# A change to a kernel

A Trainium2 kernel in Tile. Each change is traced through the code before it is run; then its result is given, and at the end why.

## The inputs

From the reference program:

~~~python
D_MODEL = 1024
BATCH = 1
SEQ = 512
DEPTH = 2
A_HEADS = 8
A_HEAD_DIM = 64
A_WIDTH = A_HEADS * A_HEAD_DIM
A_DECAY_LORA = 64
A_ICLR_LORA = 64
A_GATE_LORA = 128
A_GN_EPS = 64e-5
A_SIZES = (A_WIDTH, A_WIDTH, A_WIDTH, A_DECAY_LORA, A_ICLR_LORA, A_GATE_LORA)
A_COLS = sum(A_SIZES)
B_HEADS = 4
B_KEY_DIM = 64
B_VAL_DIM = 128
B_KEY_WIDTH = B_HEADS * B_KEY_DIM
B_VAL_WIDTH = B_HEADS * B_VAL_DIM
B_GATE_LORA = 16
B_GATE_TAU = 16.0
B_CHUNK = 64
B_NORM_EPS = 1e-5
B_SIZES = (B_KEY_WIDTH, B_KEY_WIDTH, B_VAL_WIDTH, B_VAL_WIDTH, B_GATE_LORA)
B_COLS = sum(B_SIZES)
EVEN_COLS = A_COLS + B_COLS
EVEN_OUT = A_WIDTH + B_VAL_WIDTH
C_HEADS = 8
C_HEAD_DIM = 128
C_WIDTH = C_HEADS * C_HEAD_DIM
C_IDX_HEADS = 4
C_IDX_DIM = 64
C_INDEX_TOPK = 256
C_QBLOCK = 128
C_SIZES = (C_WIDTH, C_HEAD_DIM, C_HEAD_DIM, C_IDX_HEADS * C_IDX_DIM, C_IDX_DIM, C_IDX_HEADS)
ODD_COLS = sum(C_SIZES)
ROPE_THETA = 10000.0
N_EXPERTS = 16
N_GROUPS = 4
TOP_K = 2
D_EXPERT = 256
LN_EPS = 1e-5
~~~

The reference program's inputs, by name, type and shape:

~~~text
x: float32 [1, 512, 1024]
w_in_even: float32 [1, 1024, 3344]
a_mu: float32 [1, 1792]
a_w0: float32 [1, 512]
a_w2: float32 [1, 64, 512]
a_a0: float32 [1, 512]
a_a2: float32 [1, 64, 512]
a_g2: float32 [1, 128, 512]
a_kk_scale: float32 [1, 512]
a_ka_scale: float32 [1, 512]
a_r_k: float32 [1, 8, 64]
a_gn_g: float32 [1, 512]
a_gn_b: float32 [1, 512]
b_gate_w2: float32 [1, 16, 256]
b_gate_b: float32 [1, 256]
b_norm_g: float32 [1, 512]
w_out_even: float32 [1, 1024, 1024]
w_in_odd: float32 [1, 1024, 1604]
c_ik_ln_g: float32 [1, 64]
c_ik_ln_b: float32 [1, 64]
w_out_odd: float32 [1, 1024, 1024]
ln1_g: float32 [2, 1024]
ln1_b: float32 [2, 1024]
ln2_g: float32 [2, 1024]
ln2_b: float32 [2, 1024]
router_w: float32 [1024, 16]
router_bias: float32 [16]
exp_w_gate: float32 [2, 16, 1024, 256]
exp_w_up: float32 [2, 16, 1024, 256]
exp_w_down: float32 [2, 16, 256, 1024]
~~~

## The kernel

This version passes the check below. Parts that the changes do not touch are left out, as marked.

~~~python
import math
from contextlib import ExitStack
import numpy as np
import concourse.bass as bass
import concourse.tile as tile
from concourse import mybir
from concourse._compat import with_exitstack
F32 = mybir.dt.float32
F32R = mybir.dt.float32r
I32 = mybir.dt.int32
BF16 = mybir.dt.bfloat16
AF = mybir.ActivationFunctionType
ALU = mybir.AluOpType
AX = mybir.AxisListType
PSUM = bass.MemoryType.PSUM
DRAM = bass.MemoryType.DRAM
P = 128
T = 512
# ... lines 19 to 29 stand in the diff
LN_EPS = 1e-5
PC_MU, PC_W0, PC_A0, PC_KK, PC_KA, PC_RK, PC_GNG, PC_GNB, PC_GB, PC_NG = 0, 14, 18, 22, 26, 30, 34, 38, 42, 44
NPRM = 48
# ... lines 33 to 38 left out
def split_hi_lo(nc, hi, lo, src):
    return (nc.scalar.copy(hi, src),
            nc.vector.tensor_tensor(lo, src, hi.bitcast(F32), op=ALU.subtract))
# ... lines 42 to 44 left out
    nc.tensor.matmul(out, al, bh, start=False, stop=stop)
def layer0_mixers(tc, k, I, dbg):
    nc = tc.nc
# ... lines 48 to 55 stand in the diff
        NV1, NV2, NSM, NSV, NCH = 13, 4, 3, 2, 1
        prm = cst.tile([P, NPRM], F32, name="prm")
        nc.sync.dma_start(prm, I["prm"])
# ... lines 59 to 62 left out
        xh = xp.tile([P, KC, T], F32R, name="xh", tag="xh")
        xl = xp.tile([P, KC, T], F32R, name="xl", tag="xl")
        first = k.w.get(I["w0"][0], cut=2)
        for c in range(KC):
            xr = vp.tile([P, T], F32, name="xr", tag="v", bufs=NV1)
            nc.sync.dma_start(xr, I["xT"][c * P:(c + 1) * P, :])
            split_hi_lo(nc, xh[:, c], xl[:, c], xr)
        def proj_cm(blk, ncol=P):
            wh, wl = (z[:, 0:KC * ncol].rearrange("p (k c) -> p k c", k=KC)
                      for z in (k.w.get(I["w0x"] if ncol < P else I["w0"][blk], KC * ncol) if blk else first))
            o = ps.tile([P, T], F32, name="pj", tag="pj", bufs=2)
            for c in range(KC):
                mm3(nc, o[:ncol], wh[:, c, :ncol], wl[:, c, :ncol], xh[:, c], xl[:, c], c == 0, c == KC - 1)
            return o
        def shifted(blk, dst):
            o = proj_cm(blk)
            tmp = pm.tile([P, T + 1], F32, name="shtmp", tag="shtmp")
            nc.gpsimd.memset(tmp[:, 0:1], 0.0)
            nc.scalar.activation(tmp[:, 1:T + 1], o, AF.Copy, scale=col(PC_MU, blk))
            nc.vector.scalar_tensor_tensor(dst, o, mcol(PC_MU, blk), tmp[:, 0:T], op0=ALU.mult, op1=ALU.add)
        xwa = pm.tile([P, T], F32, name="xwa", tag="xwa", bufs=1)
        shifted(0, xwa)
        xg = pm.tile([P, T], F32, name="xg", tag="xg", bufs=1)
        shifted(1, xg)
        if dbg:
            dbg("pm_xwa", xwa); dbg("pm_xg", xg)
# ... lines 89 to 96 left out
        rst = cload("c_rst", [P, T])
# ... lines 98 to 105 left out
        nc.scalar.activation(xg, xg, AF.Sigmoid)
        V = lambda name: vp.tile([P, T], F32, name=name, tag="v", bufs=NV1)
        V2 = lambda name: v2p.tile([P, T], F32, name=name, tag="v2", bufs=NV2)
        SM = lambda name, shape=(P, T): ps.tile(list(shape), F32, name=name, tag="sm", bufs=NSM)
        SV = lambda name, shape=(P, T): ps.tile(list(shape), F32, name=name, tag="sv", bufs=NSV)
        tt, stt, ts = nc.vector.tensor_tensor, nc.vector.scalar_tensor_tensor, nc.vector.tensor_scalar
# ... lines 112 to 118 left out
        def spread(small, n, V=V, SM=SM, eng=nc.gpsimd):
            w = V("sprd").rearrange("p (i e d) -> p i e d", i=NT, e=n)
            eng.tensor_copy(w, small.unsqueeze(3).to_broadcast([P, NT, n, P // n]))
            o = SM("sp")
            for i in range(NT):
# ... lines 124 to 129 stand in the diff
            nc.scalar.activation(sg, zp, AF.Sigmoid, bias=col(PC_W0, p))
            ap_ = SM("ap")
            mm(ap_, wa2[64:128, p * P:(p + 1) * P], xwa[64:128], start=True, stop=True)
# ... lines 133 to 148 left out
            pp = rp.tile([P, 8, 65], F32, name="pp", tag="pp")
# ... lines 150 to 156 left out
            ar = rp.tile([P, NT, 2, P], F32, name="ar", tag="ar")
# ... lines 158 to 184 left out
            AQ = rp.tile([P, 8, 256], F32, name="AQ", tag="AQ")
            R = rp.tile([P, NT, 2, P], F32, name="R", tag="R")
            TK = rp.tile([P, NT, 3, P], F32, name="TK", tag="TK")
# ... lines 188 to 242 left out
        def rwkv_solve(d):
            p, AQ, R, TK, xbd, ar, pp, yks, bon = (d[n] for n in ("p", "AQ", "R", "TK", "xbd", "ar", "pp", "yks", "bon"))
            U = sp.tile([P, NT, 2, P], F32, name="U", tag="U")
            for e in range(2):
# ... lines 247 to 259 left out
                z2 = SV("z2", (P, NT, P))
# ... lines 261 to 298 left out
            yp = SV("yp")
# ... lines 300 to 396 left out
        def gla_out():
# ... lines 398 to 404 left out
            for h in range(4):
# ... lines 406 to 413 left out
                if dbg:
                    dbg(f"yb{h}", k.y[:, 4 + h])
        st = [None] * 4
        for tok in L0_ORDER.split():
            if tok[0] == "p":
                st[int(tok[1])] = rwkv_pair(int(tok[1]))
            elif tok[0] == "s":
                rwkv_solve(st[int(tok[1])])
            elif tok[0] == "h":
                gla_heads(int(tok[1]))
            elif tok == "v":
                gla_v()
            elif tok == "c":
                k.constants(V)
            elif tok == "w":
                es2.close()
# ... lines 430 to 432 left out
def behind(tc, a, b, wait=False):
    c, r = mybir.DependencyClass, mybir.DependencyReason
    info = mybir.DependencyInfo(c.Sync, r.DATA) if wait else mybir.DependencyInfo(c.NoSync, r.DATA)
# ... lines 436 to 454 stand in the diff
            if self.flight and len(self.loads) >= self.flight:
                behind(self.tc, ld, self.loads[-self.flight], wait=True)
            self.loads.append(ld)
# ... lines 458 to 464 stand in the diff
    v = pool.tile(shape, F32, name=tag + "v", tag=tag + "v")
    nc.vector.tensor_scalar(v, src, scale, eps, op0=ALU.mult, op1=ALU.add)
# ... lines 467 to 479 left out
    for hf in range(2):
# ... lines 481 to 490 left out
def ln_root(nc, sm, mv, v, y, _=None):
# ... lines 492 to 496 left out
def out_proj_ln(tc, k, L, sm, hp, proj, g, b, order):
    nc = tc.nc
    gw, gs, bw = k.gw[L]
    stt = nc.vector.scalar_tensor_tensor
    B, R, HT, LG = {}, {}, {}, {}
# ... lines 502 to 506 left out
    def turn(i, hf):
        if hf == 0:
            HT[i] = hp.tile([P, KC, P], F32, name="hT", tag="hT")
        tp = k.ps.tile([P, 4, P], F32, name="htp", tag="sm", bufs=3)
        for c in range(4):
            cc = hf * 4 + c
            nc.tensor.transpose(tp[:, c], k.h[:, i, cc * P:(cc + 1) * P], k.ident)
        k.turned = nc.scalar.copy(HT[i][:, hf * 4:hf * 4 + 4], tp)
# ... lines 515 to 520 left out
        R[i] = ln_root(nc, sm, *m)
# ... lines 522 to 524 left out
        k.late = [nc.scalar.activation(t, k.eps, AF.Sigmoid)]
# ... lines 526 to 541 left out
    def rest():
# ... lines 543 to 555 left out
        def late():
# ... lines 557 to 559 left out
    before = None
    for i, hf in order:
# ... lines 562 to 587 left out
    for L in range(2):
# ... lines 589 to 597 left out
def route(nc, k, rp, sm, hp, lg, rest, dbg=None):
    tt, stt, ts = nc.vector.tensor_tensor, nc.vector.scalar_tensor_tensor, nc.vector.tensor_scalar
    R = lambda name, *sh, dt=F32: sm.tile([P] + list(sh), dt, name=name, bufs=1)
    K = lambda name, *sh, dt=F32: k.rp.tile([P] + list(sh), dt, name=name, tag=name)
# ... lines 602 to 607 left out
    pr = R("rpr", 16, 6)
# ... lines 609 to 611 left out
    gs = R("rgs", NT, 4)
    nc.vector.tensor_reduce(gs.rearrange("p i g -> p (i g)"), pr, axis=AX.X, op=ALU.max)
    gm, ing = R("rgm", NT, 1), R("ring", NT, 4)
    nc.vector.tensor_reduce(gm, gs, axis=AX.X, op=ALU.max)
    tt(ing, gs, gm.to_broadcast([P, NT, 4]), op=ALU.is_equal)
    tt(ing, ing, k.desc[:, None, 12:16].to_broadcast([P, NT, 4]), op=ALU.mult)
    nc.vector.tensor_reduce(gm, ing, axis=AX.X, op=ALU.max)
    tt(ing, ing, gm.to_broadcast([P, NT, 4]), op=ALU.not_equal)
    selm = R("rselm", NT, 16)
# ... lines 621 to 623 left out
    m8, r2, r1 = R("rm8", NT, 8), R("rr2", NT, 16), R("rr1", NT, 16)
# ... lines 625 to 629 left out
    M = R("rM", NT, 16, dt=BF16)
    ts(M, r2, BIG, None, op0=ALU.is_equal)
    cum = k.ps.tile([P, NT + 1, 16], F32, name="cum", tag="ch", bufs=1)
    for i in range(NT + 1):
        for j in range(min(i + 1, NT)):
            nc.tensor.matmul(cum[:, i], k.tri if j == i else k.ones, M[:, j], start=j == 0, stop=j == min(i, NT - 1))
# ... lines 636 to 639 left out
    OH = R("roh", 2, NT, 16)
    ts(OH[:, 0], r1, BIG, None, op0=ALU.is_equal)
    stt(OH[:, 1], r2, BIG, OH[:, 0], op0=ALU.is_equal, op1=ALU.subtract)
    L = K("rL", 2, NT, 3, 16, dt=F32R)
    tt(L[:, :, :, 0], OH, k.tok1.unsqueeze(3).to_broadcast([P, 2, NT, 16]), op=ALU.mult)
# ... lines 645 to 651 stand in the diff
    def lists(a, b):
        for n in range(8):
            nc.tensor.matmul(lst[:, a:b].rearrange("p a e -> p (a e)"), E[:, n // NT, n % NT],
                             L[:, n // NT, n % NT, a:b].rearrange("p a e -> p (a e)"), start=n == 0, stop=n == 7)
    lists(0, 1)
    tgt = K("rtgt", 16, dt=I32)
    ts(tgt, lst[:, 0], 1024.0, None, op0=ALU.add)
    gv, den, gf = R("rgv", 2, NT, 1), R("rden", NT, 1), R("rgf", 2, NT, 16)
    tt(tmp, s[:, None].to_broadcast([P, 2, NT, 16]), OH, op=ALU.mult)
    nc.vector.tensor_reduce(gv, tmp, axis=AX.X, op=ALU.add)
    tt(den, gv[:, 0], gv[:, 1], op=ALU.add)
    ts(den, den, ALPHA, None, op0=ALU.mult)
# ... lines 664 to 666 left out
    nc.scalar.copy(L[:, :, :, 1], gf)
    tt(L[:, :, :, 2], gf, L[:, :, :, 1].bitcast(F32), op=ALU.subtract)
    lists(1, 3)
    dl = K("rdl", NT, 2)
    for i in range(NT):
        ts(dl[:, i], lst[:, 0, 14:16], 1024.0 - P * i, None, op0=ALU.add)
    gate = K("rgate", 16)
    nc.scalar.copy(gate, lst[:, 1])
    tt(gate, gate, lst[:, 2], op=ALU.add)
    cnt = K("rcnt", 16)
    nc.vector.tensor_copy(cnt, cum[:, NT])
    mxc = R("rmxc", 1)
    nc.vector.tensor_reduce(mxc, cnt, axis=AX.X, op=ALU.max)
    ovf = K("rovf", 1, dt=I32)
    k.late.append(ts(ovf, mxc, 128.0, None, op0=ALU.is_gt))
    k.route = (rk, L, cnt, ovf, tgt, gate, dl)
    if dbg:
        dbg("r_gate", gate)
def overflow_lists(nc, k, rp):
    tt, stt, ts = nc.vector.tensor_tensor, nc.vector.scalar_tensor_tensor, nc.vector.tensor_scalar
    rk, Lr, cnt = k.route[:3]
    R = lambda name, *sh, dt=F32: rp.tile([P] + list(sh), dt, name=name)
    LB = R("oLB", 2, 3, 16)
    fl = R("ofl", 3, 16)
    for b in range(3):
        lst = k.ps.tile([P, 3, 16], F32, name="olst", tag="sm", bufs=3)
        n_ = 0
        for q in range(2):
            for i in range(NT):
                d = rp.tile([P, 1], F32, name="od", tag="od", bufs=2)
                ts(d, rk[:, q, i], -128.0 * (b + 1), None, op0=ALU.add)
                e_ = rp.tile([P, P], F32R, name="re", tag="re", bufs=2)
                ts(e_, k.iota, d, None, op0=ALU.is_equal)
# ... lines 700 to 704 left out
        ts(fl[:, b], cnt, 128.0 * (b + 1), None, op0=ALU.is_gt)
    f48 = fl.rearrange("p b e -> p (b e)")
    zero, inc, oh = R("ozero", 48), R("oinc", 48), R("ooh", 48)
    nc.vector.memset(zero, 0.0)
    nc.vector.tensor_tensor_scan(inc, f48, zero, 0.0, op0=ALU.add, op1=ALU.add)
    ecol = R("oecol", 3, 16)
    ts(ecol, k.desc[:, None, :].to_broadcast([P, 3, 16]), -1.0, 16.0, op0=ALU.mult, op1=ALU.add)
    tmp = R("otmp", 48)
    V = R("oV", 3, 7)
    srcs = [LB[:, 0].rearrange("p b e -> p (b e)"), LB[:, 1].rearrange("p b e -> p (b e)"), ecol.rearrange("p b e -> p (b e)")]
    for n in range(7):
        stt(oh, inc, float(n + 1), f48, op0=ALU.is_equal, op1=ALU.mult)
        for j, v in enumerate(srcs):
            tt(tmp, v, oh, op=ALU.mult)
            nc.vector.tensor_reduce(V[:, j, n:n + 1], tmp, axis=AX.X, op=ALU.add)
    tgt, ex = R("otgt", 7, dt=I32), R("oex", 7, dt=I32)
    ts(tgt, V[:, 0], 1024.0, None, op0=ALU.add)
    nc.vector.tensor_copy(ex, V[:, 2])
    return tgt, V[:, 1], ex
def overflow_block(nc, k, I, L, xp, hp, yp, xg, tgt, gate, ex, n):
    tt, stt = nc.vector.tensor_tensor, nc.vector.scalar_tensor_tensor
    e = nc.sync.value_load(ex[0:1, n:n + 1], min_val=0, max_val=15)
    nc.gpsimd.indirect_dma_start(out=xg, out_offset=None, in_=k.hD,
                                 in_offset=bass.IndirectOffsetOnAxis(ap=tgt[:, n:n + 1], axis=0),
                                 bounds_check=T - 1, oob_is_err=False)
    xT = xp.tile([P, KC, P], F32, name="oxT", tag="xgh")
    for hf in range(2):
        tp = k.ps.tile([P, 4, P], F32, name="oxtp", tag="sm", bufs=3)
        for c in range(4):
            cc = hf * 4 + c
            nc.tensor.transpose(tp[:, c], xg[:, cc * P:(cc + 1) * P], k.ident)
        nc.scalar.copy(xT[:, hf * 4:hf * 4 + 4], tp)
    gu = k.ps.tile([P, 512], F32, name="ogu", tag="pj", bufs=2)
    for j in range(4):
        w = xp.tile([P, 1024], F32, name="ow", tag="xgl")
        nc.sync.dma_start(w, I["wgu"][L, bass.ds(e, 1), :, j * 1024:(j + 1) * 1024].rearrange("o p c -> (o p) c"))
        for c2 in range(2):
            c = 2 * j + c2
            nc.tensor.matmul(gu, xT[:, c], w[:, c2 * 512:c2 * 512 + 512], start=c == 0, stop=c == KC - 1)
    sg = hp.tile([P, 256], F32, name="osg", tag="sg")
    nc.scalar.activation(sg, gu[:, 0:256], AF.Sigmoid)
    tt(sg, gu[:, 0:256], sg, op=ALU.mult)
    hh = hp.tile([P, 256], F32, name="ohh", tag="ohh", bufs=1)
    stt(hh, sg, gate[:, n:n + 1], gu[:, 256:512], op0=ALU.mult, op1=ALU.mult)
    tp = k.ps.tile([P, 2, P], F32, name="ohtp", tag="sm", bufs=3)
    for f in range(2):
        nc.tensor.transpose(tp[:, f], hh[:, f * P:(f + 1) * P], k.ident)
    ht = hp.tile([P, 2, P], F32, name="oht", tag="hth")
    nc.scalar.copy(ht, tp)
    wd = []
    for f in range(2):
        w = xp.tile([P, 1024], F32, name="ow", tag="xgl")
        nc.sync.dma_start(w, I["wdn"][L, bass.ds(e, 1), f].rearrange("o p c -> (o p) c"))
        wd.append(w)
    ys = yp.tile([P, D], F32, name="oys", tag="ys")
    for hf in range(2):
        cs = slice(hf * 512, hf * 512 + 512)
        yo = k.ps.tile([P, 512], F32, name="oyo", tag="sv", bufs=2)
        for f in range(2):
            nc.tensor.matmul(yo, ht[:, f], wd[f][:, cs], start=f == 0, stop=f == 1)
        nc.scalar.copy(ys[:, cs], yo)
    nc.gpsimd.indirect_dma_start(out=k.Y, out_offset=bass.IndirectOffsetOnAxis(ap=tgt[:, n:n + 1], axis=0),
                                 in_=ys, in_offset=None, bounds_check=T - 1, oob_is_err=False, compute_op=ALU.add)
def moe_ln(tc, k, I, L, w, xgp, xgs, tail, dbg):
    nc = tc.nc
    tt, stt = nc.vector.tensor_tensor, nc.vector.scalar_tensor_tensor
    with ExitStack() as es:
        pool = lambda name, bufs=1, **kw: es.enter_context(tc.tile_pool(name=f"{name}{L}", bufs=bufs, reuse_waits="tile", **kw))
        yp, rp, hp, xp = pool("my", 2), pool("mr"), pool("mh", 2), pool("mx", 2)
        tgt, gate, dl = k.route[4:]
        X, H = {}, {}
        def gather(e):
            xg = xgs[e % 3]
            nc.gpsimd.indirect_dma_start(out=xg, out_offset=None, in_=k.hD,
                                         in_offset=bass.IndirectOffsetOnAxis(ap=tgt[:, e:e + 1], axis=0),
                                         bounds_check=T - 1, oob_is_err=False)
            xh = xp.tile([P, KC, P], F32R, name="xgh", tag="xgh")
            xl = xp.tile([P, KC, P], F32R, name="xgl", tag="xgl")
            for hf in range(2):
                tp = k.ps.tile([P, 4, P], F32, name="xtp", tag="sm", bufs=3)
                for c in range(4):
                    cc = hf * 4 + c
# ... lines 787 to 799 stand in the diff
                    mm3(nc, gu, xh[:, c], xl[:, c], wh[:, cs], wl[:, cs], c == 0, c == KC - 1)
            sg = hp.tile([P, 256], F32, name="sg", tag="sg")
            nc.scalar.activation(sg, gu[:, 0:256], AF.Sigmoid)
            tt(sg, gu[:, 0:256], sg, op=ALU.mult)
            hh = hp.tile([P, 256], F32, name="hh", tag="hh")
            stt(hh, sg, gate[:, e:e + 1], gu[:, 256:512], op0=ALU.mult, op1=ALU.mult)
            H[e] = hh
        def hid_t(e):
            hh = H.pop(e)
# ... lines 809 to 811 left out
            hth = hp.tile([P, 2, P], F32R, name="hth", tag="hth")
            htl = hp.tile([P, 2, P], F32R, name="htl", tag="htl")
            split_hi_lo(nc, hth, htl, tp)
            H[e] = hth, htl
        def down(e):
# ... lines 817 to 823 stand in the diff
                cs = slice(hf * 512, hf * 512 + 512)
                yo = k.ps.tile([P, 512], F32, name="yo", tag="sv", bufs=2)
                for f in range(2):
                    mm3(nc, yo, hth[:, f], htl[:, f], wd[f][0][:, cs], wd[f][1][:, cs], f == 0, f == 1)
                if e >= 14:
                    split_hi_lo(nc, ys[0][:, cs], ys[1][:, cs], yo)
                else:
                    nc.scalar.copy(ys[:, cs], yo)
            if e >= 14:
                Y.append(ys)
                return
            nc.gpsimd.indirect_dma_start(out=k.Y, out_offset=bass.IndirectOffsetOnAxis(ap=tgt[:, e:e + 1], axis=0),
                                         in_=ys, in_offset=None, bounds_check=T - 1, oob_is_err=False, compute_op=ALU.add)
        Y = []
        def further():
            ov = nc.values_load(k.route[3][0:1, 0:1], min_val=0, max_val=1)
            with tc.If(ov > 0):
# ... lines 841 to 865 stand in the diff
        Z = [zp.tile([P, D], F32, name="z", tag="tl") for _ in range(NT)]
        for i in range(NT):
            ld = nc.sync.dma_start(Z[i], k.Y[i * P:(i + 1) * P, :])
        g, b = xgs[1], xgs[2]
        for v, n in ((g, "ln2g"), (b, "ln2b")):
            k.last_load = nc.sync.dma_start(v, I[n][L:L + 1, :].partition_broadcast(P))
            behind(tc, k.last_load, ld)
        S, X, ZP = {}, {}, {}
        def total(i):
            ZP[i] = [k.ps.tile([P, 512], F32, name="zt", tag=("pj", "sv")[i % 2], bufs=2) for _ in range(2)]
            for hf, zp_ in enumerate(ZP[i]):
                cs = slice(hf * 512, hf * 512 + 512)
                nc.tensor.matmul(zp_, k.ident, Z[i][:, cs], start=True, stop=False)
                for o, y in zip(onehot, Y):
# ... lines 880 to 891 left out
        def finish(i):
            X[i] = k.h[:, i] if L == 0 else Z[i]
            stt(X[i], Z[i], S[i][1], b, op0=ALU.mult, op1=ALU.add)
# ... lines 895 to 900 left out
        def gain(i):
            stt(Z[i], Z[i], -0.5, g, op0=ALU.mult, op1=ALU.mult)
            X[i] = k.h[:, i] if L == 0 else Z[i]
            nc.gpsimd.tensor_tensor(X[i], Z[i], b, op=ALU.add)
        for i in range(NT):
            total(i)
        step = {"s": stats, "c": centre, "r": root, "f": finish, "n": norm, "g": gain, "d": lambda i: done(i, X[i])}
        with tc.manual_schedule(engines={mybir.EngineType.DVE}):
            for tok in TAIL[L].split():
                step[tok[0]](int(tok[1]))
def bvec(nc, pool, src, name, n=D):
    t = pool.tile([P, n], F32, name=name)
    nc.sync.dma_start(t, src.partition_broadcast(P))
# ... lines 914 to 920 stand in the diff
        for hf in range(2):
            tp = k.ps.tile([P, 4, P], F32, name="x1tp", tag="sm", bufs=3)
# ... lines 923 to 929 stand in the diff
def dsa(tc, k, I, es, weights, xt, dbg):
    nc = tc.nc
    tt, stt, ts = nc.vector.tensor_tensor, nc.vector.scalar_tensor_tensor, nc.vector.tensor_scalar
    mm = nc.tensor.matmul
    ps = k.ps
    SM = lambda name, shape=(P, 512): ps.tile(list(shape), F32, name=name, tag="sm", bufs=3)
# ... lines 936 to 943 stand in the diff
    ikT = cst.tile([P, T], F32, name="ikT")
    iw = cst.tile([P, NT, 4], F32, name="iw")
    def chunks(name, grp, ncol, lo=None):
        n = 1024 // ncol
        n0 = len(w.loads)
        cw = [w.get(I[name][grp, :, j * n * ncol:min(KC, (j + 1) * n) * ncol], min(KC - j * n, n) * ncol, lo)
              for j in range((KC + n - 1) // n)]
# ... lines 951 to 957 stand in the diff
    ikg, ikb = bvec(nc, cst, I["ikg"], "ikg", 64), bvec(nc, cst, I["ikb"], "ikb", 64)
    def rope(dst, src, tab, nh, hd):
        h2 = hd // 2
        cosb = tab[:, 0:1].unsqueeze(1).to_broadcast([P, nh, 2, h2])
# ... lines 962 to 973 stand in the diff
        for c in range(KC):
            wh, wl = wch(c)
            mm3(nc, o[:, 0:ncol], xh[:, c], xl[:, c], wh, wl, c == 0, c == KC - 1)
        return o
    oik = cst.tile([P, NT, 68], F32, name="oik")
    def kvi(i, wch):
        tsl = slice(i * P, (i + 1) * P)
        o = proj(i, wch, 324)
        kr = wk.tile([P, 1, P], F32, name="kr", tag="kr")
        rope(kr, o[:, 0:128].unsqueeze(1), rq[:, i], 1, 128)
        nc.scalar.copy(vt[:, i], o[:, 128:256])
        nc.scalar.copy(oik[:, i], o[:, 256:324])
        tp = SM("tpk", (P, P))
        nc.tensor.transpose(tp, kr[:, 0], k.ident)
        nc.scalar.copy(kT[:, tsl], tp)
    def iq(i, wch):
        tsl = slice(i * P, (i + 1) * P)
        o = proj(i, wch, 256)
        iqr = wk.tile([P, 4, 64], F32, name="iqr", tag="iqr")
        rope(iqr, o[:, 0:256].rearrange("p (h d) -> p h d", h=4), ri[:, i], 4, 64)
        tp = SM("tpi", (P, 2, P))
        for q in range(2):
            nc.tensor.transpose(tp[:, q], iqr[:, 2 * q:2 * q + 2].rearrange("p h d -> p (h d)"), k.ident)
        nc.scalar.copy(iqT[:, :, tsl], tp)
    def ik():
        o = oik
        ts(iw, o[:, :, 64:68], 1.0 / 16.0, None, op0=ALU.mult)
# ... lines 1001 to 1008 left out
        z = wk.tile([P, NT, 64], F32, name="ikz", tag="iqr")
        tt(z, o[:, :, 0:64], bc(mv[:, :, 0:1]), op=ALU.subtract)
# ... lines 1011 to 1022 stand in the diff
            (nc.gpsimd if a_ else nc.vector).tensor_tensor(z2[:, :, a_].rearrange("p i (a d) -> p i a d", a=2), a, b, op=ALU.add)
        tp = SM("tpik", (P, NT, P))
        for i in range(NT):
            nc.tensor.transpose(tp[:, i], z2[:, i].rearrange("p a d -> p (a d)"), k.ident)
        nc.scalar.copy(ikT.rearrange("p (i t) -> p i t", i=NT), tp)
    qT, mb = {}, {}
    def q(i, hg, wch):
# ... lines 1030 to 1036 stand in the diff
            nc.tensor.transpose(tp[:, h], qr[:, h], k.ident)
        nc.scalar.copy(qT[i][:, hg * 4:hg * 4 + 4], tp)
    def select(i):
        N = (i + 1) * P
# ... lines 1041 to 1052 stand in the diff
            else:
                stt(acc[:, 0:N], rl[:, 0:N], iw[:, i, h:h + 1], acc[:, 0:N], op0=ALU.mult, op1=ALU.add)
        tt(acc[:, i * P:N], acc[:, i * P:N], cm, op=ALU.add)
        for r in range(16):
            m8 = sm.tile([P, 8], F32, name="m8", tag="m8")
            nc.vector.max(m8, acc[:, 0:N])
            nc.vector.match_replace(acc[:, 0:N], m8, acc[:, 0:N], -3e38)
# ... lines 1060 to 1066 stand in the diff
        ol = xt.tile([P, D], F32R, name="tl", tag="tl").rearrange("p (c t) -> p c t", c=KC)
        for hg in range(2):
            PT = [at.tile([P, 4, P], F32, name="PT", tag="PT", bufs=4) for _ in range(i + 1)]
            Lm = []
            for h in range(4):
                lm = at.tile([P, T], F32, name="Lm", tag="Lm", bufs=4)
# ... lines 1073 to 1077 left out
                ts(mx, mx, -sc, None, op0=ALU.mult)
# ... lines 1079 to 1081 left out
                Lm.append(lm)
            for j in range(i + 1):
                tp = SM("ptp", (P, 4, P))
                for h in range(4):
                    nc.tensor.transpose(tp[:, h], Lm[h][:, j * P:(j + 1) * P], k.ident)
                nc.scalar.copy(PT[j], tp)
            op_ = ps.tile([P, 4, P], F32, name="ao", tag="ch", bufs=1)
# ... lines 1089 to 1096 stand in the diff
        iq(i, wb)
# ... lines 1098 to 1105 stand in the diff
                q(i, hg, wq[hg])
        elif tok[0] == "s":
            select(i)
# ... lines 1109 to 1112 left out
    if dbg:
        for i in range(NT):
            dbg(f"att{i}", O[i][0].bitcast(F32))
    return w, hp, lambda c, i: (O[i][0][:, c], O[i][1][:, c])
@with_exitstack
def tile_trunk(ctx, tc, I, out, dbg=None):
    nc = tc.nc
    k = Ctx()
    k.I = I
    k.ps = ctx.enter_context(tc.tile_pool(name="ps", bufs=1, space=PSUM))
    cp = ctx.enter_context(tc.tile_pool(name="cp", bufs=1))
    dp = ctx.enter_context(tc.tile_pool(name="dp0", bufs=1, space=DRAM))
    k.ident = load_const(nc, cp, I, "c_ident", [P, P])
    hy = cp.tile([P, KC * T], F32, name="hy")
    k.rp = ctx.enter_context(tc.tile_pool(name="rp", bufs=1))
    k.y = hy.rearrange("p (c t) -> p c t", c=KC)
    k.h = hy.rearrange("p (i d) -> p i d", i=NT)
    trunk(tc, ctx, k, I, out, dp, dbg)
def trunk(tc, ctx, k, I, out, dp, dbg):
    nc = tc.nc
    with ExitStack() as es:
        def pool(name, bufs=1, to=es, **kw):
            return to.enter_context(tc.tile_pool(name=name, bufs=bufs, reuse_waits="tile", **kw))
        rc = rp = k.rp
        def constants(V):
# ... lines 1138 to 1141 left out
            k.iota = load_const(nc, k.rp, I, "c_iota", [P, P])
# ... lines 1143 to 1161 left out
        def gather_bufs(xgp):
            xgs = [xgp.tile([P, D], F32, name=f"xg{j}", tag=f"xg{j}") for j in range(3)]
            return xgs
        def load_wo(L, w, js, lo=None):
# ... lines 1166 to 1173 left out
        def mixer_out(L, proj, to, hp, order, vec):
            sm = pool(f"sm{L}", 2, to)
            g, b = vec
            for v, n in ((g, "ln1g"), (b, "ln1b")):
                nc.sync.dma_start(v, I[n][L:L + 1, :].partition_broadcast(P))
            with tc.manual_schedule(engines={mybir.EngineType.DVE, mybir.EngineType.Pool}):
                rest = out_proj_ln(tc, k, L, sm, hp, proj, g, b, order)
                route(nc, k, rp, sm, hp, k.lg, rest, dbg)
            if dbg:
                dbg(f"h{L}", k.h); dbg(f"lg{L}", k.lg)
        with ExitStack() as ex:
            with ExitStack() as e1:
                e2 = e1.enter_context(ExitStack())
                k.xp, k.pm = (e2.enter_context(tc.tile_pool(name=n, bufs=b)) for n, b in (("l0x", 1), ("l0pm", 2)))
                o = Ctx()
                def out_first():
                    few = pool("wraw", FEW, e1, side="right")
                    spl = pool("wspl0", NSPL, e1, side="right")
                    o.w = w = Weights(tc, [(few, FEW)], spl, FLIGHT)
                    o.few = few
                    o.yh = k.xp.tile([P, KC, T], F32R, name="yh", tag="xh")
                    o.yl = k.xp.tile([P, KC, T], F32R, name="yl", tag="xl")
                    o.yt = lambda c, i: tuple(z[:, c, i * P:(i + 1) * P] for z in (o.yh, o.yl))
                    for c in YORDER[:-1]:
                        split_hi_lo(nc, o.yh[:, c], o.yl[:, c], k.y[:, c])
                    o.wo = load_wo(0, w, (2, 3, 0, 1))
                    for i in PART:
                        nc.vector.scalar_tensor_tensor(half(i, 0), resid(i, 0), ALPHA, products(o.wo, o.yt, i, 0, YORDER[:-1]),
                                                       op0=ALU.mult, op1=ALU.add)
                def resid(i, hf):
                    x = k.pm.tile([P, T + 1], F32, name="xr", tag="shtmp")[:, 0:T]
                    nc.sync.dma_start(x, I["x"][i * P:(i + 1) * P, hf * 512:hf * 512 + 512])
                    return x
                def proj(i, hf):
                    if hf or i not in PART:
                        nc.vector.scalar_tensor_tensor(half(i, hf), resid(i, hf), ALPHA, products(o.wo, o.yt, i, hf, YORDER),
                                                       op0=ALU.mult, op1=ALU.add)
                    else:
                        nc.vector.tensor_tensor(half(i, hf), half(i, hf), products(o.wo, o.yt, i, hf, YORDER[-1:]), op=ALU.add)
                k.out_first = out_first
# ... lines 1214 to 1248 stand in the diff
    out = np.zeros((len(blocks), P, KC, P), w.dtype)
    for b, idx in enumerate(blocks):
        out[b] = w[:, idx].reshape(KC, P, P).transpose(1, 0, 2)
    return out.reshape(len(blocks), P, KC * P)
def host_layout(inp):
    A = {n: np.asarray(v) for n, v in inp.items()}
    I = {}
    x = A["x"][0]
    I["x"] = x
    I["xT"] = np.ascontiguousarray(x.T)
    r = lambda a, n: list(range(a, a + n))
# ... lines 1260 to 1263 left out
    mu_blocks = list(blocks)
# ... lines 1265 to 1274 left out
    for base, n, cnt in ((PC_W0, "a_w0", 4), (PC_A0, "a_a0", 4), (PC_KK, "a_kk_scale", 4), (PC_KA, "a_ka_scale", 4),
                         (PC_RK, "a_r_k", 4), (PC_GNG, "a_gn_g", 4), (PC_GNB, "a_gn_b", 4), (PC_GB, "b_gate_b", 2),
                         (PC_NG, "b_norm_g", 4)):
        prm[:, base:base + cnt] = A[n][0].reshape(cnt, P).T
# ... lines 1279 to 1286 left out
    I["wgu"] = np.ascontiguousarray(wg).reshape(2, 16, P, KC * 512)
# ... lines 1288 to 1292 left out
        I[n] = np.ascontiguousarray(z).reshape(g, P, KC * len(cols) // g)
# ... lines 1294 to 1316 left out
    same = (s // 64) == (t // 64)
# ... lines 1318 to 1336 left out
    arrays, I = {}, {}
# ... lines 1338 to 1340 left out
        I[name] = nc.dram_tensor(f"in_{name}_dram", a.shape, mybir.dt.from_np(a.dtype), kind="ExternalInput").ap()
# ... lines 1342 to 1346 left out
~~~

## The check

Each version is built for the chip and then run in the instruction-level simulator with its race detector on. The run must end, and the outputs must be finite and agree with the reference within bounds. A version can fail by a data race, a semaphore race, a deadlock, NaN or inf, wrong values, a read of memory that it has not written, or a refusal by the build. The simulator fills memory that was never written with NaN and refuses most reads of bytes that still belong to an earlier tile. Tile gives a tile its slot at its first write; tiles of one tag take their slots in the order in which the code first writes them, while other ready work may be reordered; a deadlock over slots is found when the kernel is built. The race detector takes semaphore waits and drains, with what follows from them, as order. Queue order serves between TensorE's matmuls and transposes, except in the row-tile case below; on another engine it does not order a compute instruction's write after an earlier compute instruction's read, whatever the distance. It also counts as data races, when nothing orders them, two engines on one PSUM bank and 32-partition quadrant, reads included; two matmuls from different row tiles of one tiling mode into one bank and quadrant; and two Pool instructions in which different Q7 cores both read or both write the same 16 partitions, the cores being counted from each operand's start partition. A wait on an engine's compute instruction covers its earlier compute instructions. Most reads of SBUF or PSUM bytes last written under another tensor's name are refused, padding included.

## Change 1, to the kernel above

~~~diff
--- before.py
+++ after.py
@@ -19,11 +19,17 @@
 D = 1024
 NT = T // P
 KC = D // P
-FEW = 3
+FEW = 8
 L0_ORDER = "p0 p1 c s0 v p2 h0 s1 p3 h1 s2 o s3 w"
 YORDER = [4, 5, 6, 7, 0, 1, 2, 3]
 PART = (2, 3, 0, 1)
-NRAW, NSPL, FLIGHT = (14, 4, 11, 10), 6, 3
+NRAW, NSPL, FLIGHT = (11, 4, 11, 2, 3), 5, 3
+HSLOT = ((2, 3, 0, 1), (0, 3, 2, 1))
+FUR = 14
+NPRE, LO0 = (0, 2), (0, 1, 2, 3)
+DORDER, ORD1 = "q0 s3 a0 q3 s2 q2 a3 s1 q1 a2 a1", (0, 3, 2, 1)
+ROPE, LO1 = 512, "pvvp"
+XB, PAD = 0, 2
 TAIL = ["s0 c0 r0 f0 s1 n1 d0 s2 n2 g1 s3 g2 d1 c3 r3 f3 d2 d3", "s0 c0 r0 f0 d0 s1 n1 s2 n2 g1 s3 g2 c3 r3 f3 d1 d2 d3"]
 CDEC = math.exp(-0.5)
 ALPHA = 4.0 ** 0.25
@@ -48,8 +54,10 @@
     with ExitStack() as es:
         pool = lambda name, bufs=1, to=es, **kw: to.enter_context(tc.tile_pool(name=name, bufs=bufs, **kw))
         xp, pm, cst, sml = k.xp, k.pm, pool("l0c"), pool("l0sm")
-        v2p, sp, rp, dr = pool("l0v2"), pool("l0s"), pool("l0r", 2), pool("l0d", 2, space=DRAM)
+        v2p, sp, dr = pool("l0v2"), pool("l0s"), pool("l0d", 2, space=DRAM)
+        rp1 = pool("l0r1")
         es2 = es.enter_context(ExitStack())
+        rps = pool("l0r0", 1, es2), rp1
         k.w = Weights(tc, [(pool("l0wr", 2, es2), 2)], pool("l0ws", 2, es2))
         vp, ln, kq = pool("l0v", 1, es2), pool("l0ln", 1, es2), pool("l0kq", 2, es2)
         ps = k.ps
@@ -124,6 +132,7 @@
                 nc.tensor.transpose(o[:, i * P:(i + 1) * P], w[:, i].rearrange("p e d -> p (e d)"), ident)
             return o
         def rwkv_pair(p):
+            rp = rps[p % 2]
             zp = SM("zp")
             mm(zp, wa2[0:64, p * P:(p + 1) * P], xwa[0:64], start=True, stop=True)
             sg = V("sg")
@@ -436,19 +445,23 @@
     tc.add_manual_dep(a.ins, b.ins.name, info, reason="order of transfers")
 class Weights:
     def __init__(self, tc, raws, split, flight=None):
-        self.tc, self.nc, self.split, self.flight = tc, tc.nc, split, flight
+        self.tc, self.nc, self.flight = tc, tc.nc, flight
+        self.splits = split if isinstance(split, list) else [split]
         self.loads = []
         self.rings(raws)
     def rings(self, raws):
-        self.turn, self.n = [p for p, n in raws for _ in range(n)], 0
+        self.turn, self.n = [r for raw in raws for r in ([raw[0]] * raw[1] if isinstance(raw, tuple) else [raw])], 0
+    def pair(self):
+        self.splits.append(self.splits.pop(0))
+        return [self.splits[-1].tile([P, 1024], F32R, name=n, tag=n) for n in ("wh", "wl")]
     def slot(self):
         self.n += 1
-        return self.turn[(self.n - 1) % len(self.turn)]
+        s = self.turn[(self.n - 1) % len(self.turn)]
+        return s if isinstance(s, bass.AP) else s.tile([P, 1024], F32, name="wr", tag="wr")
     def get(self, src, n=1024, lo=None, cut=1, late=()):
         nc = self.nc
-        r = self.slot().tile([P, 1024], F32, name="wr", tag="wr")
-        h = self.split.tile([P, 1024], F32R, name="wh", tag="wh")
-        l = self.split.tile([P, 1024], F32R, name="wl", tag="wl")
+        r = self.slot()
+        h, l = self.pair()
         for j in range(cut):
             s = slice(j * n // cut, (j + 1) * n // cut)
             ld = nc.sync.dma_start(r[:, s], src[:, s])
@@ -458,7 +471,7 @@
             with ExitStack() as es:
                 for ins in late:
                     es.enter_context(self.tc.issue_after(ins.ins))
-                nc.scalar.copy(h[:, s], r[:, s])
+                self.hi = nc.scalar.copy(h[:, s], r[:, s])
                 (lo or nc.vector).tensor_tensor(l[:, s], r[:, s], h[:, s].bitcast(F32), op=ALU.subtract)
         return h, l
 def rsqrt_col(nc, pool, src, scale, eps, shape, tag):
@@ -645,7 +658,7 @@
     tmp, rk = R("rtmp", 2, NT, 16), K("rk", 2, NT, 1)
     tt(tmp, cum[:, None, 0:NT].to_broadcast([P, 2, NT, 16]), OH, op=ALU.mult)
     nc.vector.tensor_reduce(rk, tmp, axis=AX.X, op=ALU.add)
-    E = hp.tile([P, 2, NT, P], F32R, name="rE", tag="hT")
+    E = k.E or hp.tile([P, 2, NT, P], F32R, name="rE", tag="hT")
     for q in range(2):
         tt(E[:, q], k.iota[:, None, :].to_broadcast([P, NT, P]), rk[:, q].to_broadcast([P, NT, P]), op=ALU.is_equal)
     lst = k.ps.tile([P, 3, 16], F32, name="lst", tag="sm", bufs=3)
@@ -787,13 +800,15 @@
                     nc.tensor.transpose(tp[:, c], xg[:, cc * P:(cc + 1) * P], k.ident)
                 split_hi_lo(nc, xh[:, hf * 4:hf * 4 + 4], xl[:, hf * 4:hf * 4 + 4], tp)
             X[e] = xh, xl
-        def gate_up(e, mid=None):
+        W = {}
+        def chunk(e, j):
+            return w.get(I["wgu"][L, e, :, j * 1024:(j + 1) * 1024], lo=nc.gpsimd if (j in LO0 if e == 0 else j == (1 if e > 13 else 3)) else None,
+                         late=k.late if e < 2 and (e or j > 1) else ())
+        def gate_up(e):
             xh, xl = X.pop(e)
             gu = k.ps.tile([P, 512], F32, name="gu", tag="pj", bufs=2)
             for j in range(4):
-                if j == 2 and mid:
-                    mid()
-                wh, wl = w.get(I["wgu"][L, e, :, j * 1024:(j + 1) * 1024], lo=nc.gpsimd if j == 3 or e == 0 else None, late=k.late if e < 2 and (e or j > 1) else ())
+                wh, wl = W.pop((e, j), None) or chunk(e, j)
                 for c2 in range(2):
                     c = 2 * j + c2
                     cs = slice(c2 * 512, c2 * 512 + 512)
@@ -817,7 +832,7 @@
             hth, htl = H.pop(e)
             wd = [w.get(I["wdn"][L, e, f], late=k.late if e < 2 else ()) for f in range(2)]
             if e >= 14:
-                ys = tuple(w.split.tile([P, D], F32R, name=n, tag=n) for n in ("wh", "wl"))
+                ys = w.pair()
             else:
                 ys = yp.tile([P, D], F32, name="ys", tag="ys")
             for hf in range(2):
@@ -841,25 +856,28 @@
                 tgt2, gate2, ex = overflow_lists(nc, k, rp)
                 for n in range(7):
                     overflow_block(nc, k, I, L, xp, hp, yp, xgs[0], tgt2, gate2, ex, n)
+        for j in range(NPRE[L]):
+            W[0, j] = chunk(0, j)
+        if FUR == -2:
+            further()
         gather(0)
         gather(1)
-        onehot = [xgp.tile([P, NT, P], F32R, name=f"onehot{j}") for j in range(2)]
+        if FUR == -1:
+            further()
+        E = k.E or xgp.tile([P, 2, NT, P], F32R, name="onehot")
+        onehot = [E[:, j] for j in range(2)]
         for j, o in enumerate(onehot):
             tt(o, k.iota[:, None, :].to_broadcast([P, NT, P]), dl[:, :, j:j + 1].to_broadcast([P, NT, P]), op=ALU.is_equal)
         gate_up(0)
         for e in range(16):
-            if e == 15:
+            if e == FUR:
                 further()
             hid_t(e)
             if e + 2 < 16:
                 gather(e + 2)
-            if e + 1 < 15:
+            if e + 1 < 16:
                 gate_up(e + 1)
-                down(e)
-            elif e == 14:
-                gate_up(15, lambda: down(14))
-            else:
-                down(15)
+            down(e)
     zp, done = tail()
     with ExitStack() as es:
         sm = es.enter_context(tc.tile_pool(name=f"msm{L}", bufs=2, reuse_waits="tile"))
@@ -914,7 +932,7 @@
     return t
 def x1_split(nc, k, open_pool):
     xt = k.x1p = open_pool()
-    k.x1 = []
+    k.x1, k.split = [], {}
     def done(i, x):
         h = xt.tile([P, D], F32R, name="th", tag="th").rearrange("p (c t) -> p c t", c=KC)
         l = xt.tile([P, D], F32R, name="tl", tag="tl").rearrange("p (c t) -> p c t", c=KC)
@@ -923,7 +941,7 @@
             for c in range(4):
                 cc = hf * 4 + c
                 nc.tensor.transpose(tp[:, c], x[:, cc * P:(cc + 1) * P], k.ident)
-            last = split_hi_lo(nc, h[:, hf * 4:hf * 4 + 4], l[:, hf * 4:hf * 4 + 4], tp)
+            k.split[i, hf] = last = split_hi_lo(nc, h[:, hf * 4:hf * 4 + 4], l[:, hf * 4:hf * 4 + 4], tp)
         k.x1.append((h, l))
         k.after = last
     return xt, done
@@ -936,8 +954,14 @@
     SV = lambda name, shape=(P, 512): ps.tile(list(shape), F32, name=name, tag="sv", bufs=2)
     pool = lambda name, bufs=1, **kw: es.enter_context(tc.tile_pool(name=name, bufs=bufs, side="right", reuse_waits="tile", **kw))
     at, sm, wk, cst = pool("da", 2), pool("ds", 2), pool("dw", 2), pool("dc")
+    pool("pad").tile([P, PAD * 256], F32, name="pad")
     w = weights()
     hp = pool("dh")
+    turns = [0] * 4
+    def part(j):
+        turns[j] += 1
+        return k.room[j][:, turns[j] % 2 * 512:turns[j] % 2 * 512 + 512]
+    LOS = [nc.gpsimd if c == "p" else None for c in LO1]
     kT = cst.tile([P, T], F32, name="kT")
     vt = cst.tile([P, NT, P], F32, name="vt")
     iqT = hp.tile([P, 2, T], F32, name="iqT", tag="hT")
@@ -951,7 +975,8 @@
         behind(tc, w.loads[n0], k.last_load)
         k.last_load = w.loads[-1]
         return lambda c: tuple(z[:, (c % n) * ncol:(c % n + 1) * ncol] for z in cw[c // n])
-    wa = chunks("w1a", 0, 324)
+    wa = chunks("w1a", 0, 324, LOS[0])
+    if XB: behind(tc, k.split[XB, 0][0], w.hi)
     rq = load_const(nc, cst, I, "c_ropeq", [P, NT, 2, 64])
     ri = load_const(nc, cst, I, "c_ropei", [P, NT, 2, 32])
     cm = load_const(nc, cst, I, "c_caus", [P, P])
@@ -962,12 +987,12 @@
         sinb = tab[:, 1:2].to_broadcast([P, nh, h2])
         s4 = src.rearrange("p h (a d) -> p h a d", a=2)
         v = lambda z: z[:, 0:nh * hd].rearrange("p (h a d) -> p h a d", h=nh, a=2)
-        a = v(wk.tile([P, 512], F32, name="rpa", tag="rpa"))
+        a = v(part(0))
         tt(a, s4, cosb, op=ALU.mult)
-        b = v(wk.tile([P, 512], F32, name="rpb", tag="rpb", bufs=1))
+        b = v(k.room[3][:, 0:512])
         stt(b[:, :, 0], s4[:, :, 1], -1.0, sinb, op0=ALU.mult, op1=ALU.mult)
         tt(b[:, :, 1], s4[:, :, 0], sinb, op=ALU.mult)
-        nc.gpsimd.tensor_tensor(dst.rearrange("p h (a d) -> p h a d", a=2), a, b, op=ALU.add)
+        (nc.gpsimd if nh * hd > ROPE else nc.vector).tensor_tensor(dst.rearrange("p h (a d) -> p h a d", a=2), a, b, op=ALU.add)
     def proj(i, wch, ncol):
         o = ps.tile([P, 512], F32, name="pq", tag="pj", bufs=2)
         xh, xl = k.x1[i]
@@ -1011,12 +1036,12 @@
         tt(z, z, bc(rs), op=ALU.mult)
         tt(z, z, ikg[:, None, :].to_broadcast([P, NT, 64]), op=ALU.mult)
         tt(z, z, ikb[:, None, :].to_broadcast([P, NT, 64]), op=ALU.add)
-        z2 = wk.tile([P, NT, 2, 64], F32, name="ikz2", tag="qr")
+        z2 = part(1).rearrange("p (i a d) -> p i a d", i=NT, a=2)
         v = lambda y: y[:, 0:NT * 64].rearrange("p (i a d) -> p i a d", i=NT, a=2)
-        a = v(wk.tile([P, 512], F32, name="rpa", tag="rpa"))
+        a = v(part(0))
         z4 = z.rearrange("p i (a d) -> p i a d", a=2)
         tt(a, z4, ri[:, :, 0:1].to_broadcast([P, NT, 2, 32]), op=ALU.mult)
-        b = v(wk.tile([P, 512], F32, name="rpb", tag="rpb", bufs=1))
+        b = v(k.room[3][:, 0:512])
         stt(b[:, :, 0], z4[:, :, 1], -1.0, ri[:, :, 1], op0=ALU.mult, op1=ALU.mult)
         tt(b[:, :, 1], z4[:, :, 0], ri[:, :, 1], op=ALU.mult)
         for a_ in range(2):
@@ -1030,7 +1055,7 @@
         if hg == 0:
             qT[i] = at.tile([P, 8, P], F32, name="qT", tag="qT")
         o = proj(i, wch, 512)
-        qr = wk.tile([P, 4, P], F32, name="qr", tag="qr")
+        qr = part(1).rearrange("p (h d) -> p h d", h=4)
         rope(qr, o.rearrange("p (h d) -> p h d", h=4), rq[:, i], 4, 128)
         tp = SM("tpq", (P, 4, P))
         for h in range(4):
@@ -1041,12 +1066,12 @@
         if i == 0:
             mb[0] = cm
             return
-        acc = wk.tile([P, T], F32, name="acc", tag="acc", bufs=1)
+        acc = k.room[3][:, 512:1024]
         for h in range(4):
             hs = slice(64 * (h % 2), 64 * (h % 2) + 64)
             sp = SV("isc")
             mm(sp[:, 0:N], iqT[hs, h // 2, i * P:(i + 1) * P], ikT[hs, 0:N], start=True, stop=True)
-            rl = wk.tile([P, T], F32, name="rl", tag="rl")
+            rl = part(2)
             nc.scalar.activation(rl[:, 0:N], sp[:, 0:N], AF.Relu)
             if h == 0:
                 ts(acc[:, 0:N], rl[:, 0:N], iw[:, i, h:h + 1], None, op0=ALU.mult)
@@ -1060,7 +1085,7 @@
         mb[i] = at.tile([P, T], F32, name="mb", tag="mb")
         ts(mb[i][:, 0:N], acc[:, 0:N], -3e38, -1e30, op0=ALU.not_equal, op1=ALU.mult)
     sc = 128.0 ** -0.5
-    O = []
+    O = {}
     def attend(i):
         N = (i + 1) * P
         oh = xt.tile([P, D], F32R, name="th", tag="th").rearrange("p (c t) -> p c t", c=KC)
@@ -1089,8 +1114,8 @@
             for j in range(i + 1):
                 mm(op_.rearrange("p h t -> p (h t)"), vt[:, j], PT[j].rearrange("p h t -> p (h t)"), start=j == 0, stop=j == i)
             split_hi_lo(nc, oh[:, hg * 4:hg * 4 + 4], ol[:, hg * 4:hg * 4 + 4], op_)
-        O.append((oh, ol))
-    wb = chunks("w1b", 0, 256, nc.gpsimd)
+        O[i] = oh, ol
+    wb = chunks("w1b", 0, 256, LOS[1])
     for i in range(NT):
         kvi(i, wa)
     for i in range(NT):
@@ -1098,8 +1123,8 @@
         if i == 0:
             ik()
     with tc.issue_after(k.after[0].ins), tc.issue_after(k.after[1].ins):
-        wq = [chunks("w1q", 0, 512), chunks("w1q", 1, 512, nc.gpsimd)]
-    for tok in "q0 s1 q1 a0 s2 q2 a1 s3 q3 a2 a3".split():
+        wq = [chunks("w1q", 0, 512, LOS[2]), chunks("w1q", 1, 512, LOS[3])]
+    for tok in DORDER.split():
         i = int(tok[1])
         if tok[0] == "q":
             for hg in range(2):
@@ -1214,35 +1239,43 @@
                 layer0_mixers(tc, k, I, dbg)
                 w, few, c = o.w, o.few, YORDER[-1]
                 split_hi_lo(nc, o.yh[:, c], o.yl[:, c], k.y[:, c])
-                raws = [(pool("wraw0", NRAW[0], e1, side="right"), NRAW[0]), (few, FEW)]
+                raws = [(few, FEW), (pool("wraw0", NRAW[0], e1, side="right"), NRAW[0])]
                 w.rings(raws)
                 xgp = pool("xg0_", 1, e1, side="right")
                 xgs = gather_bufs(xgp)
+                k.E = xgp.tile([P, 2, NT, P], F32R, name="rE")
                 nc.gpsimd.memset(xgs[0], 0.0)
                 mixer_out(0, proj, e2, pool("hTp", 1, e2), [(i, hf) for i in (2, 3, 0, 1) for hf in range(2)], xgs[1:])
                 e2.close()
-                w.rings(raws + [(pool("wraw0b", NRAW[1], e1, side="right"), NRAW[1])])
-                moe_ln(tc, k, I, 0, w, xgp, xgs,
-                       lambda: x1_split(nc, k, lambda: pool("x1t", NT, ex)), dbg)
+                elow = e1.enter_context(ExitStack())
+                low = pool("wrawb", NRAW[1], elow)
+                w.rings(raws + [(low, NRAW[1])] + [k.h[:, i] for i in HSLOT[0]])
+                moe_ln(tc, k, I, 0, w, xgp, xgs, lambda: elow.close() or x1_split(nc, k, lambda: pool("x1t", NT, ex)), dbg)
             if dbg:
                 dbg("x1", k.h)
+            few = pool("wraw1", 3, side="right")
+            room = pool("room", side="right")
+            k.room = [room.tile([P, D], F32, name=f"room{j}") for j in range(4)]
             with ExitStack() as e1:
-                w, hp, yt = dsa(tc, k, I, e1, lambda: Weights(tc, [(pool("wraw1", 3, e1, side="right"), 3)], pool("wspl1", 8, e1, side="right")),
-                                k.x1p, dbg)
+                w, hp, yt = dsa(tc, k, I, e1, lambda: Weights(tc, [(few, 3)], [p for n in (5, 3) for p in [pool(f"wspl{n}", n, e1, side="right")] * n]), k.x1p, dbg)
                 lnp = pool("lnp1", 1, e1)
+                k.E = None
                 wo = load_wo(1, w, range(NT), nc.gpsimd)
                 def proj(i, hf):
                     nc.vector.scalar_tensor_tensor(half(i, hf), half(i, hf), ALPHA, products(wo, yt, i, hf, range(KC)),
                                                    op0=ALU.mult, op1=ALU.add)
-                mixer_out(1, proj, e1, hp, [(i, hf) for i in range(NT) for hf in range(2)],
+                mixer_out(1, proj, e1, hp, [(i, hf) for i in ORD1 for hf in range(2)],
                           [lnp.tile([P, D], F32, name=n) for n in ("ln1g", "ln1b")])
         with ExitStack() as e1:
+            right = lambda name, n: (pool(name, n, e1, side="right"), n)
+            raws = [(few, 3)] + k.room + [right("wraw2", NRAW[2])]
             xgp = pool("xg1_", 1, e1, side="right")
             xgs = gather_bufs(xgp)
             for xg in xgs:
                 nc.gpsimd.memset(xg, 0.0)
-            w = Weights(tc, [(pool(f"wraw2{n}", NRAW[n], e1, side="right"), NRAW[n]) for n in (2, 3)],
-                        pool("wspl2", NSPL, e1, side="right"), FLIGHT)
+            spl = right("wspl2", NSPL)[0]
+            raws += [k.h[:, i] for i in HSLOT[1]] + [right("wraw3", NRAW[3]), right("wraw4", NRAW[4])]
+            w = Weights(tc, raws, spl, FLIGHT)
             moe_ln(tc, k, I, 1, w, xgp, xgs, lambda: (
                 pool("zt", NT, e1), lambda i, x: nc.sync.dma_start(out[i * P:(i + 1) * P, :], x)), dbg)
 def _blocks(w, blocks):
~~~

### Trace

1. Hunks in order.
- Constants: FEW 8, NRAW (11,4,11,2,3), NSPL 5, FUR 14, NPRE (0,2), DORDER, ORD1, ROPE 512, XB 0, PAD 2.
- `l0r` (2 bufs) becomes `rps`: `l0r0` in `es2`, `l0r1` in `es`; `rwkv_pair` takes `rps[p % 2]`.
- `Weights`: `slot` may return an AP; `pair` rotates split pools.
- `route`: `E = k.E or hp.tile(...)`.
- `moe_ln`: `chunk`, prefetch `W`, `ys = w.pair()`, `onehot` views of `E`, `further()` at e == 14, plain loop order.
- `x1_split` records `k.split`.
- `dsa`: `pad` tile, `part(j)` halves of `k.room`, rope add engine, `O` a dict, DORDER.
- `trunk`: `k.E` in `xgp`, pool `low`, `k.h[:, i]` and room tiles in the raw rings, split pools of 5 and 3, ORD1.

2. `rps`. Order p0 p1 s0 p2 s1 p3 s2 o s3 w. Pool 0 has one slot per tag: p0 writes, s0 reads, p2 writes after s0, s2 reads. Pool 1: p1, s1, p3, s3. Each rewrite follows the solve of the earlier pair in program order, as with two shared bufs. `es2.close()` comes at w, after s2. No slot cycle.

3. `k.E or ...`. In layer 0 `k.E` is a tile and its truth value is taken; the tile class is not printed. In layer 0 route writes `E[:, q]` on VectorE, `lists` reads it on TensorE, and `moe_ln` rewrites it as `onehot`. This is one tile, so the access history orders the rewrite after `lists(1, 3)`. `overflow_lists` uses its own `e_`. `xgp` stays open in `e1` through the tail. In layer 1 `k.E = None` is set before `mixer_out(1, ...)`, and `moe_ln` allocates `onehot` [P,2,NT,P], fully written by the two `tt`. Closed.

4. `k.h` as raw slot, layer 0. The ring after `w.rings` has 8+11+4+4 = 27 entries, with `n` reset to 0. Gets: gate_up(0) 1-4; trip 0 gives 5-8 and 9-10; trip 1 11-16; trip 2 17-22; trip 3 gate_up(4) 23-26 and down(3) 27-28. Entries 24-27 write `k.h[:, 2], [:, 3], [:, 0], [:, 1]`. The total is 96 gets, so `k.h` is also written at 51-54 and 78-81. Is `k.h` still needed? `gather` reads `k.hD`. `total` reads `Z`, loaded from `k.Y`. `den` is scaled by ALPHA, which fits a residual held in `k.Y`. `finish` and `gain` write `X[i] = k.h[:, i]` whole from `Z` and `b` and do not read it. The readers of the old `k.h` (`turn`, the copies to DRAM) precede the loads on the same tile `hy`, so they are tracked. Lines 880-891 are left out; the printed lines show no later read of the old values.

5. Ring slot counts. Pool `few` has 8 bufs and 8 consecutive entries; each raw tile is released after `copy` and the subtract, which need only a split pair. `out_first` uses `few` for eight gets, and the tag rotation continues. No raw tile waits on a later instruction.

6. Split pool, NSPL 5. `load_wo(0, w, (2,3,0,1))`: lines are left out; four indices for each of two halves make eight pairs, and the `PART` products free three pairs of the first half, so 5 slots serve. Steady state: `gate_up` pairs are consumed in turn by `mm3`; `down` holds two. Last trips: further(), hid_t(14), gate_up(15) takes pairs a-d. down(14) takes wd0, wd1 and ys14. wd0 takes the fifth slot, and wd1 and ys14 take slots freed by the gate_up(15) matmuls, which are earlier on TensorE. down(15) takes wd0, wd1 and ys15 while ys14 lives until the tail. At most 4 are live, or 6 if down(14)'s wd pair were unreleased, but those are freed by down(14)'s own matmuls. First writes follow program order: wd, then ys. No deadlock.

7. Prefetch, layer 1. `chunk(0,0)` and `chunk(0,1)` hold 2 of 5 pairs. `late` is empty for e = 0, j ≤ 1. FUR is neither -2 nor -1, so no `If` stands between them and `gate_up(0)`, where `W.pop` returns a non-empty list-unpacked tuple. Closed.

8. `further()` at e == 14. Before it stand gather(15) (trip 13, `xgs[0]`, already transposed into `X[15]`), gate_up(14) and down(13). Inside the block `overflow_block` allocates tag `xgh` and tag `xgl` in `xp` (2 bufs). `X[15]` is live across the block and holds one slot of each, since gate_up(15) comes after. In the passing order both were free. One slot of `xgl` remains.
- `xT`: one `xgh` tile per block, freed after its matmuls; one slot suffices.
- Gate loop: `w` for j = 0..3, each read by two matmuls before the next; one slot suffices.
- Down part: `for f in range(2): w = xp.tile(..., tag="xgl")`, `wd.append(w)`. Then `for hf: for f: matmul(yo, ht[:, f], wd[f][:, cs])`. Matmul order: (hf0, wd0), (hf0, wd1), (hf1, wd0), (hf1, wd1).

9. Can wd0 be released before wd1 is written? wd0's release needs (hf1, wd0). Without program order on TensorE the scheduler could issue (hf0, wd0), then (hf1, wd0) into a second `sv` tile, since `sv` has 2 bufs and ready work may be reordered. The hf0 `yo` is first written by (hf0, f0), the hf1 `yo` by (hf1, f0), in code order. Neither depends on wd1: hf1's `yo` is a separate tile and bank, and `ys` is written only by the copies. Both `sv` slots are free, as down(13)'s `yo` tiles are consumed before the block. So wd0 is released, wd1 takes the slot, and both groups finish. This corrects the suspicion of step 8: no cycle is forced.

10. Other tags in the block. `hh` of expert 14 is live, but the block uses `ohh`. `sg`, `hth`, `ys`, `pj` and `sm` hold nothing live: `H[13]` is consumed in down(13), `gu`(14) already read. The `xgs[0]` gather follows gather(15)'s transposes on the same tile. The overflow accumulate into `k.Y` precedes no scatter now, as 14 and 15 go through `Y`.

11. Room tiles. `part(0)` alternates halves. Each `a`, `b`, `qr`, `z2`, `rl` and `acc` is written before it is read: `a` and `b` over `nh*hd` columns, `acc[:, 0:N]` at h == 0. With `nh*hd` ≤ 512 the add is on VectorE, all operands in SBUF from partition 0. Room tiles are F32 [P,1024] and live in `es`, so later raw loads reuse the same names. Overlaps are in one tile's history.

12. DORDER against `qT` and `mb` (2 bufs each). `qT`: q0 and q3 fill both; a0 precedes q3; q2 takes q0's slot; a3 precedes q1, which takes q3's. `mb`: s3, s2, then s1 after a3. `a0` needs `mb[0]`; DORDER has no s0, nor had the old string, and lines 1109-1112 are left out. Both strings lack it, so `mb[0]` must be set in the omitted lines.

13. `th`/`tl` (NT = 4 slots, all held by `k.x1`). a0 needs a slot: `k.x1[0]` is freed after q0, with all kvi and iq done. a3 comes after q3 and q2; a2 and a1 after q1. Each attend finds a freed slot. The wq pairs: four chunks per group, eight live, against pools of 5 + 3 in a rotation of period 8, which fits exactly once wa and wb are consumed.

14. `pad` is never written or read. Space cannot be totalled: some tiles stand in lines left out. Pool `low` closes before `x1t` opens, after `mx` pools close, which keeps stack order.

15. Weighing. No fault is certain on the printed lines. The riskiest new access is the second `xgl` tile in `overflow_block` while `X[15]` holds a slot; it is closed by `yo = k.ps.tile(..., tag="sv", bufs=2)`, which lets both wd0 matmuls run first. If TensorE kept code order there, the build would find a deadlock. SBUF space and the omitted reads of `k.h` remain open. The forecast is a pass, with deadlock next.

Verdict before the run: it passes the check (chance of passing: 57 in 100).

### Result

The version deadlocked.

~~~text
DeadlockException: Deadlock detected!
Tile wh_6133 (needed by I-6136, InstTensorCopy from kernel.py::474) is waiting for a slot of tag 'wh' (without tag= or offset=, a tile's tag is its name) of pool 'wspl0' (bufs=5); all of that tag's slots are held by wh_6074, wh_6086, wh_6098, wh_6110, wh_6127.
Tile oxT_5601 (needed by I-5392, BassTileConditionalBlock from kernel.py::855) is waiting for a slot of tag 'xgh' of pool 'mx0' (bufs=2); only 1 of that tag's slots is held (by xgh_5276), but this control-flow block can't start until as many are free as its body uses.
If the tiles on a line above must be live at the same time, raise bufs= for their tag or give some of them another tag.
  line 1376, in kernel: with tile.TileContext(nc) as tc:
~~~

## Trying a fix

The second line of the message starts the cycle. The block at line 855 needs both slots of `xgh` in `mx0` (bufs=2) free before it starts, and `xgh_5276` holds one. That is `X[15]`: `gather(15)` runs in trip 13, and `gate_up(15)` reads it only after `further()` in trip 14. `gate_up(15)` cannot overtake the block, since its `gu` has tag `pj` and the block's `ogu` comes first in code. So its four pairs, likely wh_6074 to wh_6110, and `down(14)`'s first, wh_6127, keep all 5 slots of `wspl0`, and wh_6133 waits. `FUR = 14` sets this off; the old order opened the block at 15, after `gate_up(15)`. A repair must let `gate_up(15)` precede the block. Raising bufs costs space, so the constant is the place. `FUR == -1` would repeat the slip but is never taken.

~~~diff
--- before.py
+++ after.py
@@ -26,5 +26,5 @@
 NRAW, NSPL, FLIGHT = (11, 4, 11, 2, 3), 5, 3
 HSLOT = ((2, 3, 0, 1), (0, 3, 2, 1))
-FUR = 14
+FUR = 15
 NPRE, LO0 = (0, 2), (0, 1, 2, 3)
 DORDER, ORD1 = "q0 s3 a0 q3 s2 q2 a3 s1 q1 a2 a1", (0, 3, 2, 1)
~~~

At e == 15 both `gate_up(15)` and `down(14)` stand before the block, so `X` is empty and no `xgh`, `xgl` or `pj` slot waits on later code. Only `hh` of expert 15 and the pair `ys` of expert 14 stay live, and the block uses neither tag. `down(15)` then needs three pairs beside that one, 4 of 5. The rest of the change is untested: a deadlock in layer 1, a race or wrong values may have been hidden. A pass is still the likelier result. Chance of passing: 77 in 100.

The patched version passed the check.

The build now gets past the slot cycle and the whole check passes; the version was not run on a chip. The patch cures the fault by giving up one part of the change, the block at trip 14. The `FUR == -1` branch, which no run took, still stands after two gathers. The forecast's "Only" is too narrow: `onehot`, which the tail reads, also stays live across the block. Its sentence "A repair must let `gate_up(15)` precede the block" is too strict: another tag for the block's `oxT` and `ow` tiles, or `FUR = -2`, which puts the block before every gather, would also keep `X[15]` from holding a slot that the block needs. Neither was tried.

## Why change 1 failed

The rule that decides the case comes from the message: a control-flow block cannot start until as many slots of a tag are free as its body uses. Where the body uses both slots of a tag, one free slot that straight-line code could use in turn is not enough.

Before the change, `further()` stood at `e == 15`. By then `gate_up(15, ...)` had consumed `X[15]`, and no later gather had filled the tag again.

On a chip. The build stops while the instructions are being ordered, so no program exists and nothing reaches a chip.

The trace in hindsight. Step 8 reached the place, noting that `X[15]` "holds one slot of each", then closed `xgh` with "one slot suffices". It counted slots inside `with tc.If(ov > 0):` as in straight-line code, one tile after another. The printed code showed a two-slot tag shared by a live outer tile and the body, with the releasing `gate_up(15)` after the block.

Step 9 rested on the same assumption: its reordering of the `wd[0]` matmuls presumes that the block starts. Step 10 found `pj` free but did not ask whether `gu` must follow `ogu`. Step 6's "No deadlock" holds only if the `gate_up(15)` matmuls can run, and in the failing version they could not.

The `xgl` risk ranked first in step 15 has the same origin, though the message does not name that tag. In the patched version `X[15]` is consumed before the block, so it holds no `xgl` slot either. Step 4's counts (96 gets; 24-27, 51-54, 78-81) are right.

To carry over. When a change moves a `tc.If` block, or moves other work across one, list every tag its body allocates. Count as held each outer tile of that tag that is written before the block and whose last reader cannot run before it, and check that as many slots remain free as the body uses. The block needs its slots free before it starts, so one free slot reused in turn may not be enough.
